# A change to a kernel

A Trainium2 kernel in Tile for eight cores. Each change is traced through the code before it is run; then its result is given, and at the end why.

## The inputs

From the reference program:

~~~python
D_MODEL = 1024
BATCH = 1
SEQ = 1024
DEPTH = 1
HEAD_DIM = 64
GRID_W = 64
NA_HEADS = 8
NA_KH_MAX = 8
NA_KW = 16
NA_QCB = NA_KW
NA_SPAN = 2 * NA_KW
SW_HEADS = 8
SW_KV_HEADS = 2
SW_WINDOW = 128
SW_BLOCK = 128
T5_BUCKETS = 32
T5_MAX_DIST = 128
FFN_HIDDEN = -(-8 * D_MODEL // (3 * 256)) * 256
A_W = NA_HEADS * HEAD_DIM
B_QW = SW_HEADS * HEAD_DIM
B_KVW = SW_KV_HEADS * HEAD_DIM
IN_WIDTHS = [A_W, A_W, A_W, B_QW, B_KVW, B_KVW, D_MODEL, D_MODEL]
IN_WIDTH = sum(IN_WIDTHS)
IN_SPLITS = list(np.cumsum(IN_WIDTHS)[:-1])
RMS_EPS = 1e-6
NEG_INF = -1e30
kernel_name = "hybrid_natten_swa_gated_encoder_block"
_drawn_inputs = setup_float32
def setup_float32(seed: int = 0) -> dict:
    key = jax.random.key(0)
    ks = jax.random.split(key, 18)
    f32 = jnp.float32
    def w(k, shape, fan_in):
        return jax.random.normal(k, shape, f32) * fan_in ** -0.5
    def gain(k, shape):
        return 1.0 + 0.05 * jax.random.normal(k, shape, f32)
    return {
        "x": jax.random.normal(ks[0], (BATCH, SEQ, D_MODEL), f32),
        "norm_mix": gain(ks[1], (DEPTH, D_MODEL)),
        "w_in": w(ks[2], (DEPTH, D_MODEL, IN_WIDTH), D_MODEL),
        "q_norm_a": gain(ks[3], (DEPTH, HEAD_DIM)),
        "k_norm_a": gain(ks[4], (DEPTH, HEAD_DIM)),
        "rpb_a": 0.1 * jax.random.normal(ks[5], (DEPTH, 2 * NA_KH_MAX - 1, 2 * NA_KW - 1, NA_HEADS), f32),
        "q_norm_b": gain(ks[6], (DEPTH, HEAD_DIM)),
        "k_norm_b": gain(ks[7], (DEPTH, HEAD_DIM)),
        "sink_b": 1.0 + 0.5 * jax.random.normal(ks[8], (DEPTH, SW_HEADS), f32),
        "t5_table": 0.1 * jax.random.normal(ks[9], (T5_BUCKETS, SW_HEADS), f32),
        "w_branch_a": w(ks[10], (DEPTH, A_W, D_MODEL), A_W),
        "w_branch_b": w(ks[11], (DEPTH, B_QW, D_MODEL), B_QW),
        "w_out": w(ks[12], (DEPTH, D_MODEL, D_MODEL), D_MODEL),
        "norm_ffn": gain(ks[13], (DEPTH, D_MODEL)),
        "w_gate": w(ks[14], (DEPTH, D_MODEL, FFN_HIDDEN), D_MODEL),
        "w_up": w(ks[15], (DEPTH, D_MODEL, FFN_HIDDEN), D_MODEL),
        "w_down": w(ks[16], (DEPTH, FFN_HIDDEN, D_MODEL), FFN_HIDDEN),
    }
def setup_float32(seed=0):
    import zlib
    import numpy as np
    out = dict(_drawn_inputs(seed))
    spreads = {}
    factors = {'norm_mix': 5.489,
     'q_norm_a': 8.0,
     'k_norm_a': 8.0,
     'rpb_a': 6.878,
     'q_norm_b': 8.0,
     'k_norm_b': 8.0,
     'sink_b': 8.0,
     't5_table': 8.0,
     'norm_ffn': 6.508}
    for name, (base, spread) in spreads.items():
        noise = np.random.default_rng([zlib.crc32(name.encode()), seed]).standard_normal(out[name].shape)
        drawn = base * np.exp(spread * noise) if base else spread * noise
        out[name] = __import__('jax').numpy.asarray(drawn.astype(out[name].dtype))
    for name, factor in factors.items():
        out[name] = (out[name] * factor).astype(out[name].dtype)
    return out
def setup_inputs():
    return {k: jnp.asarray(v).astype(jnp.bfloat16) for k, v in setup_float32(0).items()}
~~~

## The kernel

This version passes the check below. Lines that stand in the diff are not repeated here, as marked.

~~~python
import numpy as np
import ml_dtypes
import concourse.bass as bass
from concourse import mybir
BF = mybir.dt.bfloat16
F16 = mybir.dt.float16
F32 = mybir.dt.float32
AF = mybir.ActivationFunctionType
ALU = mybir.AluOpType
AX = mybir.AxisListType
ALL = ("core_a", "core_b", "hbm")
GROUPS = [list(range(8))]
NEG = -1e30
EPS = 1e-6
SPAN = [0, 8, 24, 32]
TYPE = [0, 1, 1, 2]
def input_shard_spec():
    return {
        "rpb_a": (None, None, None, ALL),
        "sink_b": (None, ALL),
        "t5_table": (None, ALL),
    }
def _t5_onehot():
    rel = np.arange(-128, 129)
    half, max_exact = 16, 8
    ret = (rel > 0).astype(np.int32) * half
    n = np.abs(rel)
    large = max_exact + (np.log(np.maximum(n, 1) / max_exact) / np.log(128 / max_exact) * (half - max_exact)).astype(np.int32)
    large = np.minimum(large, half - 1)
    bucket = ret + np.where(n < max_exact, n, large)
    oh = np.zeros((32, 512), np.float32)
    mask = np.full((1, 512), NEG, np.float32)
    for i, b in enumerate(bucket):
        oh[b, 127 + i] = 1.0
        mask[0, 127 + i] = 0.0
    return oh.astype(ml_dtypes.bfloat16), mask
def kernel(tc, ins, outs):
    nc = tc.nc
    pid = nc.partition_id()
    out = outs[0][0]
    x = ins["x"][0]
    w_in = ins["w_in"][0]
    onehot_np, mask_np = _t5_onehot()
    c_onehot = nc.inline_tensor(onehot_np, name="c_onehot")
# ... lines 45 to 158 stand in the diff
        for i in range(4):
            t_ = rp.tile([128, 2, 1024], BF, tag="ring", bufs=NRING, name="wab")
            nc.sync.dma_start(out=t_[0:64], in_=wba_v[:, 2 * i:2 * i + 2])
            nc.sync.dma_start(out=t_[64:128], in_=wbb_v[:, 2 * i:2 * i + 2])
# ... lines 163 to 203 stand in the diff
            nc.scalar.activation(sq[:], pj[:, 0:256], AF.Square)
# ... lines 205 to 226 stand in the diff
                                         start=True, stop=True)
# ... lines 228 to 317 stand in the diff
                    nc.tensor.matmul(pa_[:, i], lhsT=wab[r // 2][0:64, r % 2, c * 128:(c + 1) * 128], rhs=orecv[0:64, r], start=(r == 0), stop=(r == 7))
# ... lines 319 to 332 stand in the diff
            junk = wp.tile([128, 1024], BF, tag="junk", bufs=1, name="junk")
            nc.scalar.activation(junk[:, 0:512], x2[:, hf * 512:(hf + 1) * 512], AF.Square, accum_out=ss2[:, hf:hf + 1])
# ... lines 335 to 379 stand in the diff
~~~

## The check

Each version is built for the chip and then run in the instruction-level simulator with its race detector on. The run must end, and the outputs must be finite and agree with the reference within bounds. A version can fail by a data race, a semaphore race, a deadlock, NaN or inf, wrong values, a read of memory that it has not written, or a refusal by the build. The simulator fills memory that was never written with NaN and refuses most reads of bytes that still belong to an earlier tile. Tile gives a tile its slot at its first write; tiles of one tag take their slots in the order in which the code first writes them, while other ready work may be reordered; a deadlock over slots is found when the kernel is built.

## Change 1, to the kernel above

~~~diff
--- before.py
+++ after.py
@@ -45,114 +45,106 @@
     c_mask = nc.inline_tensor(mask_np, name="c_mask")
     c_neg = nc.inline_tensor(np.full((16, 3 * 15 * 32), NEG, np.float32).astype(ml_dtypes.bfloat16), name="c_neg")
     c_ident = nc.inline_tensor(np.eye(128, dtype=np.float16), name="c_ident")
-    c_flip = nc.inline_tensor(np.eye(128)[::-1].astype(ml_dtypes.bfloat16), name="c_flip")
     sel_np = np.zeros((2, 64, 4, 2, 32), np.float32)
     for j in range(4):
         for r in range(2):
             for c in range(32):
                 sel_np[r, SPAN[j] + c, j, r, c] = 1.0
-    c_sel = nc.inline_tensor(sel_np.reshape(128, 256).astype(ml_dtypes.bfloat16), name="c_sel")
+    cb_np = np.concatenate([np.eye(128), np.eye(128)[::-1], sel_np.reshape(128, 256)], axis=1)
+    c_b = nc.inline_tensor(cb_np.astype(ml_dtypes.bfloat16), name="c_b")
     rskew = nc.dram_tensor("rskew", [3, 16, 15, 32], BF)
     tbrow = nc.dram_tensor("tbrow", [1, 512], BF)
     with tc.sbuf_pool(name="const", bufs=1) as cp, \
          tc.sbuf_pool(name="work", bufs=2) as wp, \
          tc.sbuf_pool(name="ring", bufs=1) as rp, \
          tc.psum_pool(name="ps", bufs=1) as pp:
-        def psA(dt=F32, shape=(128, 512)):
-            return pp.tile(list(shape), dt, tag="pa", bufs=3, name="pa")
-        def psB(dt=F32, shape=(128, 512)):
-            return pp.tile(list(shape), dt, tag="pb", bufs=3, name="pb")
-        def psC(dt=F32, shape=(128, 512)):
-            return pp.tile(list(shape), dt, tag="pc", bufs=2, name="pc")
+        def ps(tag, shape=(128, 512), dt=F32):
+            return pp.tile(list(shape), dt, tag=tag, bufs=2, name="ps_" + tag)
+        nc.scalar.preload_act_table_set("natural_log_exp_and_others")
+        cb = cp.tile([128, 512], BF, name="cb")
+        nc.scalar.dma_start(out=cb[:], in_=c_b[:, :])
+        identb, flip, sel = cb[:, 0:128], cb[:, 128:256], cb[:, 256:512].rearrange("p (j c) -> p j c", j=4)
         ident = cp.tile([128, 128], F16, name="ident")
         nc.scalar.dma_start(out=ident[:], in_=c_ident[:, :])
-        sel = cp.tile([128, 4, 64], BF, name="sel")
-        nc.scalar.dma_start(out=sel[:].rearrange("p j c -> p (j c)"), in_=c_sel[:, :])
         g_mix = cp.tile([128, 8], BF, name="g_mix")
         nc.scalar.dma_start(out=g_mix[:], in_=ins["norm_mix"][0].rearrange("(k p) -> p k", p=128))
-        rpb = ins["rpb_a"]
-        rt = rpb[0, 0:1, 0:1, 0:1]
-        nc.gpsimd.dma_start(out=rskew.ap().rearrange("a b c d -> (a b c d)").rearrange("(p f) -> p f", p=16), in_=c_neg[:, :])
-        def src(off, ap):
-            return bass.AP(tensor=rt.tensor, offset=rt.offset + off, ap=ap)
-        def dst(off, ap):
-            t = rskew.ap()
-            return bass.AP(tensor=t.tensor, offset=off, ap=ap)
-        TS = 16 * 480
-        nc.gpsimd.dma_start(out=dst(TS, [[481, 16], [32, 15], [1, 16]]), in_=src(7, [[0, 16], [31, 15], [1, 16]]))
-        nc.gpsimd.dma_start(out=dst(8 * 480, [[481, 8], [32, 15], [1, 16]]), in_=src(7, [[0, 8], [31, 15], [1, 16]]))
-        nc.gpsimd.dma_start(out=dst(2 * TS + 8, [[481, 9], [32, 15], [1, 16]]), in_=src(7, [[0, 9], [31, 15], [1, 16]]))
-        for c in range(8):
-            nc.gpsimd.dma_start(out=dst(c * 480, [[32, 15], [1, 16]]), in_=src(15 - c, [[31, 15], [1, 16]]))
-        for c in range(9, 16):
-            nc.gpsimd.dma_start(out=dst(2 * TS + c * 480 + 16, [[32, 15], [1, 16]]), in_=src(15 - c, [[31, 15], [1, 16]]))
-        xs = []
-        def load_x(t):
-            xt = wp.tile([128, 1024], BF, tag="x", bufs=4, name="xt")
-            nc.sync.dma_start(out=xt[:], in_=x[t * 128:(t + 1) * 128, :])
-            xs.append(xt)
+        xs = [wp.tile([128, 1024], BF, tag="x", bufs=8, name="xt") for _ in range(8)]
         wq = cp.tile([128, 8, 384], BF, name="wq")
         wv = w_in.rearrange("(k p) c -> p k c", p=128)
-        load_x(0)
-        load_x(1)
+        def load_x(t):
+            nc.sync.dma_start(out=xs[t][:], in_=x[t * 128:(t + 1) * 128, :])
         kv = pid // 4
+        for t in range(3):
+            load_x(t)
         for i, off in ((0, pid * 64), (2, pid * 64 + 512), (1, pid * 64 + 1536), (3, kv * 64 + 2048), (4, kv * 64 + 2176), (5, pid * 64 + 1024)):
             nc.sync.dma_start(out=wq[:, :, i * 64:(i + 1) * 64], in_=wv[:, :, bass.ds(off, 64)])
-        for t in range(2, 8):
+        for t in range(3, 8):
             load_x(t)
-        eps1 = cp.tile([128, 1], F32, name="eps1")
-        nc.vector.memset(eps1[:], EPS)
-        eps64 = cp.tile([128, 1], F32, name="eps64")
-        nc.vector.memset(eps64[:], 64 * EPS)
-        gains = cp.tile([128, 2], BF, name="gains")
-        for i, (n, p0) in enumerate((("q_norm_a", 0), ("k_norm_a", 0), ("q_norm_b", 64), ("k_norm_b", 64))):
-            nc.scalar.dma_start(out=gains[p0:p0 + 64, i % 2:i % 2 + 1], in_=ins[n][0].rearrange("(p o) -> p o", o=1))
-        gain = cp.tile([128, 2], F32, name="gain")
-        nc.vector.tensor_copy(gain[:, 0:1], gains[:, 0:1])
-        nc.vector.tensor_scalar(out=gain[:, 1:2], in0=gains[:, 1:2], scalar1=8.0, scalar2=None, op0=ALU.mult)
-        g_ffn = cp.tile([128, 8], BF, name="g_ffn")
-        nc.scalar.dma_start(out=g_ffn[:], in_=ins["norm_ffn"][0].rearrange("(k p) -> p k", p=128))
-        sink = cp.tile([128, 1], BF, name="sink")
-        nc.scalar.dma_start(out=sink[:], in_=ins["sink_b"][0:1, 0:1].to_broadcast([128, 1]))
-        sinkf = cp.tile([128, 1], F32, name="sinkf")
-        nc.vector.tensor_copy(sinkf[:], sink[:])
+        x_own = cp.tile([128, 1024], BF, name="x_own")
+        nc.sync.dma_start(out=x_own[:], in_=x[bass.ds(pid * 128, 128), :])
         t5 = cp.tile([32, 1], BF, name="t5")
         nc.scalar.dma_start(out=t5[:], in_=ins["t5_table"][:, :])
         onehot = cp.tile([32, 512], BF, name="onehot")
         nc.scalar.dma_start(out=onehot[:], in_=c_onehot[:, :])
         mask = cp.tile([1, 512], F32, name="mask")
         nc.scalar.dma_start(out=mask[:], in_=c_mask[:, :])
-        bias_a = cp.tile([128, 2, 3, 384], BF, name="bias_a")
-        nc.gpsimd.memset(bias_a[:], NEG)
+        gains = cp.tile([128, 2], BF, name="gains")
+        for i, (n, p0) in enumerate((("q_norm_a", 0), ("k_norm_a", 0), ("q_norm_b", 64), ("k_norm_b", 64))):
+            nc.scalar.dma_start(out=gains[p0:p0 + 64, i % 2:i % 2 + 1], in_=ins[n][0].rearrange("(p o) -> p o", o=1))
+        sink = cp.tile([128, 1], BF, name="sink")
+        nc.scalar.dma_start(out=sink[:], in_=ins["sink_b"][0:1, 0:1].to_broadcast([128, 1]))
+        g_ffn = cp.tile([128, 8], BF, name="g_ffn")
+        nc.scalar.dma_start(out=g_ffn[:], in_=ins["norm_ffn"][0].rearrange("(k p) -> p k", p=128))
+        rt = ins["rpb_a"][0, 0:1, 0:1, 0:1]
+        nc.gpsimd.dma_start(out=rskew.ap().rearrange("a b c d -> (a b c d)").rearrange("(p f) -> p f", p=16), in_=c_neg[:, :])
+        def src(off, ap):
+            return bass.AP(tensor=rt.tensor, offset=rt.offset + off, ap=ap)
+        def dst(off, ap):
+            return bass.AP(tensor=rskew.ap().tensor, offset=off, ap=ap)
+        TS = 16 * 480
+        nc.gpsimd.dma_start(out=dst(TS, [[481, 16], [32, 15], [1, 16]]), in_=src(7, [[0, 16], [31, 15], [1, 16]]))
+        nc.gpsimd.dma_start(out=dst(8 * 480, [[481, 8], [32, 15], [1, 16]]), in_=src(7, [[0, 8], [31, 15], [1, 16]]))
+        nc.gpsimd.dma_start(out=dst(2 * TS + 8, [[481, 9], [32, 15], [1, 16]]), in_=src(7, [[0, 9], [31, 15], [1, 16]]))
+        nc.gpsimd.dma_start(out=dst(0, [[32, 15], [480, 8], [1, 16]]), in_=src(15, [[31, 15], [-1, 8], [1, 16]]))
+        nc.gpsimd.dma_start(out=dst(2 * TS + 9 * 480 + 16, [[32, 15], [480, 7], [1, 16]]), in_=src(6, [[31, 15], [-1, 7], [1, 16]]))
+        eps1 = cp.tile([128, 1], F32, name="eps1")
+        nc.vector.memset(eps1[:], EPS)
+        bias_r = cp.tile([128, 2, 3, 384], BF, name="bias_r")
+        nc.vector.memset(bias_r[:], NEG)
+        gain = cp.tile([128, 2], F32, name="gain")
+        nc.vector.tensor_scalar(out=gain[:, 0:1], in0=gains[:, 0:1], scalar1=-1.0, scalar2=None, op0=ALU.mult)
+        nc.vector.tensor_scalar(out=gain[:, 1:2], in0=gains[:, 1:2], scalar1=8.0, scalar2=None, op0=ALU.mult)
+        nsink = cp.tile([128, 1], F32, name="nsink")
+        nc.vector.tensor_scalar(out=nsink[:], in0=sink[:], scalar1=-1.0, scalar2=None, op0=ALU.mult)
         for r in range(16):
             g, rs = r // 8, min(max(r - 4, 0), 8)
-            kr0 = 4 * g
-            c0 = (rs - kr0) * 32
+            c0 = (rs - 4 * g) * 32
             p0 = (r - 8 * g) * 16
-            nc.gpsimd.dma_start(out=bias_a[p0:p0 + 16, g, :, c0:c0 + 256],
+            nc.gpsimd.dma_start(out=bias_r[p0:p0 + 16, g, :, c0:c0 + 256],
                                 in_=dst((rs - r + 7) * 32, [[480, 16], [TS, 3], [1, 256]]))
-        tb_ps = psC()
+        bias_a = cp.tile([128, 2, 3, 384], BF, name="bias_a")
+        for g in range(2):
+            nc.gpsimd.tensor_scalar(out=bias_a[:, g], in0=bias_r[:, g], scalar1=-1.0, scalar2=None, op0=ALU.mult)
+        tb_ps = ps("o")
         nc.tensor.matmul(tb_ps[0:1, :], lhsT=t5[:], rhs=onehot[:], start=True, stop=True)
         tb_sb = cp.tile([1, 512], BF, name="tb_sb")
         nc.vector.tensor_tensor(out=tb_sb[:], in0=tb_ps[0:1, :], in1=mask[:], op=ALU.add)
         nc.scalar.dma_start(out=tbrow[:, :], in_=tb_sb[:])
         bias_f = cp.tile([128, 384], BF, name="bias_f")
-        tbt = tbrow.ap()
-        nc.scalar.dma_start(out=bias_f[:], in_=bass.AP(tensor=tbt.tensor, offset=0, ap=[[1, 128], [1, 384]]))
-        flip = cp.tile([128, 128], BF, name="flip")
-        nc.scalar.dma_start(out=flip[:], in_=c_flip[:, :])
-        bb_ps = psC()
-        nc.tensor.matmul(bb_ps[:, 0:384], lhsT=flip[:], rhs=bias_f[:], start=True, stop=True)
+        nc.scalar.dma_start(out=bias_f[:], in_=bass.AP(tensor=tbrow.ap().tensor, offset=0, ap=[[1, 128], [1, 384]]))
         bias_b = cp.tile([128, 384], BF, name="bias_b")
-        nc.vector.tensor_copy(bias_b[:], bb_ps[:, 0:384])
+        sb_mid = [cp.tile([128, 385], F32, name=f"sb_mid{i}") for i in range(3)]
+        sb_end = [cp.tile([128, 257], F32, name=f"sb_end{i}") for i in range(2)]
+        for s in sb_mid:
+            nc.gpsimd.tensor_copy(s[:, 384:385], nsink[:])
+        for s in sb_end:
+            nc.gpsimd.tensor_copy(s[:, 256:257], nsink[:])
         NRING = 22
         def ring(shape, src_ap, name):
             t_ = rp.tile(shape, BF, tag="ring", bufs=NRING, name=name)
             nc.sync.dma_start(out=t_[:], in_=src_ap)
             return t_
         wgate_in = [ring([128, 8, 256], wv[:, :, 2304 + h * 256:2304 + (h + 1) * 256], "wgi") for h in range(8)]
-        x_own = cp.tile([128, 1024], BF, name="x_own")
-        nc.sync.dma_start(out=x_own[:], in_=x[bass.ds(pid * 128, 128), :])
         wab = []
         wba_v = ins["w_branch_a"][0].rearrange("(h d) n -> d h n", d=64)
         wbb_v = ins["w_branch_b"][0].rearrange("(h d) n -> d h n", d=64)
@@ -163,41 +155,52 @@
             wab.append(t_)
         wo_v = ins["w_out"][0].rearrange("(k p) n -> p k n", p=128)
         wo = [ring([128, 2, 1024], wo_v[:, 2 * i:2 * i + 2], "wo") for i in range(4)]
-        ffn_w = []
         wg_v = ins["w_gate"][0].rearrange("(k p) n -> p k n", p=128)
         wu_v = ins["w_up"][0].rearrange("(k p) n -> p k n", p=128)
         wd_v = ins["w_down"][0].rearrange("(k p) n -> p k n", p=128)
+        ffn_w = []
         for j in range(11):
             gt = ring([128, 8, 256], wg_v[:, :, j * 256:(j + 1) * 256], "gt")
             ut = ring([128, 8, 256], wu_v[:, :, j * 256:(j + 1) * 256], "ut")
-            dt_ = ring([128, 2, 1024], wd_v[:, 2 * j:2 * j + 2, :], "dt_")
-            ffn_w.append((gt, ut, dt_))
+            ffn_w.append((gt, ut))
+        dn_w = []
+        for hf in range(2):
+            for i in range(0, 22, 4):
+                n = min(4, 22 - i)
+                dn_w.append(ring([128, n, 512], wd_v[:, i:i + n, hf * 512:(hf + 1) * 512], "dn"))
         wg16 = cp.tile([128, 8, 384], F16, name="wg16")
-        for i in range(6):
-            nc.vector.tensor_tensor(out=wg16[:, :, i * 64:(i + 1) * 64], in0=wq[:, :, i * 64:(i + 1) * 64],
-                                    in1=g_mix[:].unsqueeze(2).to_broadcast([128, 8, 64]), op=ALU.mult)
-        hT = cp.tile([128, 8, 8, 128], F16, tag="big", name="hT")
+        for k in range(8):
+            nc.vector.tensor_scalar(out=wg16[:, k], in0=wq[:, k], scalar1=g_mix[:, k:k + 1], scalar2=None, op0=ALU.mult)
+        hT = cp.tile([128, 8, 8, 128], BF, name="hT")
         qT = cp.tile([128, 1024], F16, name="qT")
         kT = cp.tile([128, 1024], F16, name="kT")
         qv = qT[0:64].rearrange("p (g j r c) -> p g j r c", g=2, j=4, r=8)
+        kvw = kT[0:64].rearrange("p (r c) -> p r c", c=64)
         v_a = cp.tile([128, 4, 4, 64], BF, name="v_a")
         v_t = cp.tile([128, 8, 128], BF, name="v_t")
-        for t in range(8):
-            xt = xs[t]
+        stat = {}
+        def norm_stats(xt, name):
             junk = wp.tile([128, 1024], BF, tag="junk", bufs=1, name="junk")
             ss = wp.tile([128, 1], F32, tag="ss", bufs=4, name="ss")
             nc.scalar.activation(junk[:], xt[:], AF.Square, accum_out=ss[:])
-            rx = wp.tile([128, 1], F32, tag="rx", bufs=4, name="rx")
-            nc.scalar.activation(rx[:], ss[:], AF.Sqrt, bias=eps1[:], scale=1.0 / 1024)
-            nc.vector.reciprocal(rx[:], rx[:])
-            h = wp.tile([128, 1024], F16, tag="h", bufs=2, name="h")
-            nc.vector.tensor_scalar(out=h[:], in0=xt[:], scalar1=rx[:], scalar2=None, op0=ALU.mult)
-            tp = psB(F16, (128, 8, 128))
+            rx = wp.tile([128, 1], F32, tag="rx", bufs=10, name="rx")
+            nc.scalar.activation(rx[:], ss[:], AF.Ln, bias=eps1[:], scale=1.0 / 1024)
+            nc.scalar.activation(rx[:], rx[:], AF.Exp, scale=-0.5)
+            return ss, rx
+        def st_x(t):
+            ss, rx = norm_stats(xs[t], "x")
+            ev = wp.tile([128, 1], F32, tag="ev", bufs=4, name="ev")
+            nc.vector.tensor_scalar(out=ev[:], in0=ss[:], scalar1=64 * EPS / 1024, scalar2=64 * EPS * EPS, op0=ALU.mult, op1=ALU.add)
+            stat[t] = (rx, ev)
+            tp = ps("tp", (128, 8, 128), BF)
             for k in range(8):
-                nc.tensor.transpose(tp[:, k], h[:, k * 128:(k + 1) * 128], ident[:])
-            nc.vector.tensor_copy(hT[:, t, 0:4], tp[:, 0:4])
-            nc.scalar.copy(hT[:, t, 4:8], tp[:, 4:8])
-            pj = psA()
+                nc.tensor.transpose(tp[:, k], xs[t][:, k * 128:(k + 1) * 128], identb)
+            nc.vector.tensor_copy(hT[:, t, 0:5], tp[:, 0:5])
+            nc.scalar.copy(hT[:, t, 5:8], tp[:, 5:8])
+        qks = {}
+        def st_proj(t):
+            rx, ev = stat[t]
+            pj = ps("pj")
             for k in range(8):
                 nc.tensor.matmul(pj[:, 0:384], lhsT=hT[:, t, k], rhs=wg16[:, k], start=(k == 0), stop=(k == 7))
             sq = wp.tile([128, 256], F32, tag="sq", bufs=2, name="sq")
@@ -205,22 +208,25 @@
             sr = wp.tile([128, 4], F32, tag="sr", bufs=2, name="sr")
             nc.vector.tensor_reduce(out=sr[:], in_=sq[:].rearrange("p (h d) -> p h d", d=64), axis=AX.X, op=ALU.add)
             rr = wp.tile([128, 4], F32, tag="rr", bufs=2, name="rr")
-            nc.scalar.activation(rr[:], sr[:], AF.Sqrt, bias=eps64[:])
-            nc.vector.reciprocal(rr[:], rr[:])
-            qk = wp.tile([128, 256], F16, tag="qk", bufs=2, name="qk")
+            nc.scalar.activation(rr[:], sr[:], AF.Ln, bias=ev[:])
+            nc.scalar.activation(rr[:], rr[:], AF.Exp, scale=-0.5)
+            nc.scalar.activation(v_t[:, t], pj[:, 256:384], AF.Copy, scale=rx[:])
+            qk = wp.tile([128, 256], F16, tag="qk", bufs=3, name="qk")
             nc.vector.tensor_tensor(out=qk[:].rearrange("p (h d) -> p h d", d=64), in0=pj[:, 0:256].rearrange("p (h d) -> p h d", d=64),
                                     in1=rr[:].unsqueeze(2).to_broadcast([128, 4, 64]), op=ALU.mult)
-            nc.scalar.copy(v_t[:, t], pj[:, 256:384])
-            tq = psB(F16, (128, 2, 128))
+            qks[t] = qk
+        def st_qk(t):
+            qk = qks[t]
+            tq = ps("tp", (128, 2, 128), F16)
             nc.tensor.transpose(tq[:, 0], qk[:, 0:128], ident[:])
             nc.tensor.transpose(tq[:, 1], qk[:, 128:256], ident[:])
+            nc.vector.tensor_scalar(out=kT[:, t * 128:(t + 1) * 128], in0=tq[:, 1], scalar1=gain[:, 1:2], scalar2=None, op0=ALU.mult)
             nc.vector.tensor_scalar(out=qT[64:128, t * 128:(t + 1) * 128], in0=tq[64:128, 0], scalar1=gain[64:128, 0:1], scalar2=None, op0=ALU.mult)
             nc.vector.tensor_scalar(out=qv[:, t // 4, :, 2 * (t % 4):2 * (t % 4) + 2, :], in0=tq[0:64, 0].rearrange("p (r j c) -> p j r c", r=2, j=4),
                                     scalar1=gain[0:64, 0:1], scalar2=None, op0=ALU.mult)
-            nc.vector.tensor_scalar(out=kT[:, t * 128:(t + 1) * 128], in0=tq[:, 1], scalar1=gain[:, 1:2], scalar2=None, op0=ALU.mult)
             if t % 2 == 1:
                 G = t // 2
-                pv = psC()
+                pv = ps("o")
                 for j in range(4):
                     for r2 in range(2):
                         nc.tensor.matmul(pv[r2 * 64:(r2 + 1) * 64, j * 64:(j + 1) * 64], lhsT=sel[:, j], rhs=v_t[:, 2 * G + r2, 64:128],
@@ -228,90 +234,133 @@
                 nc.scalar.copy(v_a[:, G], pv[:, 0:256].rearrange("p (j d) -> p j d", d=64))
         OT = cp.tile([128, 8, 128], BF, name="OT")
         OTf = OT[:].rearrange("p s t -> p (s t)")
-        def softmax_tail(s_ap, m, n, nkeys):
-            nm = wp.tile([128, 1], F32, tag="nm", bufs=4, name="nm")
-            nc.vector.tensor_scalar(out=nm[:], in0=m[:], scalar1=-1.0, scalar2=None, op0=ALU.mult)
+        blk = {}
+        def st_score(kind, n):
+            s_ps = ps("s")
+            m = wp.tile([128, 1], F32, tag="m", bufs=4, name="m")
+            if kind == "a":
+                g, j = n // 4, n % 4
+                nk = 352 if g == 0 else 384
+                ne = nk
+                nc.tensor.matmul(s_ps[:, 0:nk], lhsT=qT[0:64, n * 128:(n + 1) * 128],
+                                 rhs=kvw[:, 4 * g:4 * g + nk // 32, SPAN[j]:SPAN[j] + 32], start=True, stop=True)
+                s = wp.tile([128, 384], F32, tag="s", bufs=3, name="s")
+                bias, init = bias_a[:, g, TYPE[j], 0:nk], 1e30
+                vs = [v_a[0:min(128, nk - c * 128), g + c, j] for c in range(3)]
+            else:
+                lo, hi = max(0, n - 1), min(8, n + 2)
+                nk = (hi - lo) * 128
+                ne = nk + 1
+                b0 = (lo - n + 1) * 128
+                nc.tensor.matmul(s_ps[:, 0:nk], lhsT=qT[64:128, n * 128:(n + 1) * 128], rhs=kT[64:128, lo * 128:hi * 128], start=True, stop=True)
+                s = sb_end[n // 7] if n in (0, 7) else sb_mid[n % 3]
+                bias, init = bias_b[:, b0:b0 + nk], nsink[:]
+                vs = [v_t[:, lo + c, 0:64] for c in range(hi - lo)]
+            nc.vector.tensor_tensor_reduce(out=s[:, 0:nk], in0=s_ps[:, 0:nk], in1=bias, scale=1.0, scalar=init,
+                                           op0=ALU.add, op1=ALU.min, accum_out=m[:])
             p = wp.tile([128, 385], F16, tag="p", bufs=3, name="p")
             sm = wp.tile([128, 1], F32, tag="sm", bufs=4, name="sm")
-            nc.scalar.activation(p[:, 0:n], s_ap, AF.Exp, bias=nm[:], accum_out=sm[:])
+            nc.scalar.activation(p[:, 0:ne], s[:, 0:ne], AF.Exp, bias=m[:], scale=-1.0, accum_out=sm[:])
             rs = wp.tile([128, 1], F32, tag="rs", bufs=4, name="rs")
             nc.vector.reciprocal(rs[:], sm[:])
             pn = wp.tile([128, 384], F16, tag="pn", bufs=3, name="pn")
-            nc.vector.tensor_scalar(out=pn[:, 0:nkeys], in0=p[:, 0:nkeys], scalar1=rs[:], scalar2=0.5, op0=ALU.mult, op1=ALU.mult)
-            return pn
-        def transpose_p(pn, nk):
-            tp = psB(F16, (128, 3, 128))
-            nch = (nk + 127) // 128
-            for c in range(nch):
+            nc.vector.tensor_scalar(out=pn[:, 0:nk], in0=p[:, 0:nk], scalar1=rs[:], scalar2=None, op0=ALU.mult)
+            blk[kind, n] = [pn, nk, vs]
+        def st_pt(kind, n):
+            pn, nk, vs = blk[kind, n]
+            tp = ps("tp", (128, 3, 128), F16)
+            pT = wp.tile([128, 3, 128], F16, tag="pT", bufs=3, name="pT")
+            full, w = nk // 128, nk % 128
+            for c in range((nk + 127) // 128):
+                cw = min(128, nk - c * 128)
+                nc.tensor.transpose(tp[0:cw, c], pn[:, c * 128:c * 128 + cw], ident[:])
+            nc.scalar.copy(pT[:, 0:full], tp[:, 0:full])
+            if w:
+                nc.vector.tensor_copy(pT[0:w, full], tp[0:w, full])
+            blk[kind, n].append(pT)
+        o_of = {}
+        def st_o(kind, n):
+            pn, nk, vs, pT = blk[kind, n]
+            h = n // 4
+            if n % 4 == 0:
+                o_of[kind] = ps("o")
+            o = o_of[kind][0:64] if kind == "a" else o_of[kind][64:128]
+            for c, v in enumerate(vs):
                 w = min(128, nk - c * 128)
-                nc.tensor.transpose(tp[0:w, c], pn[:, c * 128:c * 128 + w], ident[:])
-            pT = wp.tile([128, 3, 128], F16, tag="pT", bufs=3, name="pT")
-            full = nk // 128
-            nc.vector.tensor_copy(pT[:, 0:full], tp[:, 0:full])
-            if nk % 128:
-                w = nk % 128
-                nc.vector.tensor_copy(pT[0:w, full], tp[0:w, full])
-            return pT
-        kvw = kT[0:64].rearrange("p (r c) -> p r c", c=64)
-        for g in range(2):
-            nk = 352 if g == 0 else 384
-            o_ps = psC()
-            for j in range(4):
-                s_ps = psA()
-                nc.tensor.matmul(s_ps[:, 0:nk], lhsT=qT[0:64, (g * 4 + j) * 128:(g * 4 + j + 1) * 128],
-                                 rhs=kvw[:, 4 * g:4 * g + nk // 32, SPAN[j]:SPAN[j] + 32], start=True, stop=True)
-                s = wp.tile([128, 384], F32, tag="s", bufs=3, name="s")
-                m = wp.tile([128, 1], F32, tag="m", bufs=4, name="m")
-                nc.vector.tensor_tensor_reduce(out=s[:, 0:nk], in0=s_ps[:, 0:nk], in1=bias_a[:, g, TYPE[j], 0:nk], scale=1.0,
-                                               scalar=NEG, op0=ALU.add, op1=ALU.max, accum_out=m[:])
-                pn = softmax_tail(s[:, 0:nk], m, nk, nk)
-                pT = transpose_p(pn, nk)
-                for c in range(3):
-                    w = min(128, nk - c * 128)
-                    nc.tensor.matmul(o_ps[0:64, j * 128:(j + 1) * 128], lhsT=v_a[0:w, g + c, j], rhs=pT[0:w, c],
-                                     start=(c == 0), stop=(c == 2))
-            nc.vector.tensor_copy(OTf[0:64, g * 512:(g + 1) * 512].rearrange("p (r j c) -> p j r c", r=8, j=4),
-                                  o_ps[0:64].rearrange("p (j r c) -> p j r c", j=4, r=8))
-        for half in range(2):
-            o_ps = psC()
-            for b in range(4):
-                n = half * 4 + b
-                lo, hi = max(0, n - 1), min(8, n + 2)
-                nk = (hi - lo) * 128
-                b0 = (lo - n + 1) * 128
-                s_ps = psA()
-                nc.tensor.matmul(s_ps[:, 0:nk], lhsT=qT[64:128, n * 128:(n + 1) * 128], rhs=kT[64:128, lo * 128:hi * 128], start=True, stop=True)
-                s = wp.tile([128, 385], F32, tag="sb", bufs=3, name="sb")
-                m = wp.tile([128, 1], F32, tag="m", bufs=4, name="m")
-                nc.vector.tensor_tensor_reduce(out=s[:, 0:nk], in0=s_ps[:, 0:nk], in1=bias_b[:, b0:b0 + nk], scale=1.0,
-                                               scalar=sinkf[:], op0=ALU.add, op1=ALU.max, accum_out=m[:])
-                nc.vector.tensor_copy(s[:, nk:nk + 1], sinkf[:])
-                pn = softmax_tail(s[:, 0:nk + 1], m, nk + 1, nk)
-                pT = transpose_p(pn, nk)
-                for c in range(hi - lo):
-                    nc.tensor.matmul(o_ps[64:128, b * 128:(b + 1) * 128], lhsT=v_t[:, lo + c, 0:64], rhs=pT[:, c],
-                                     start=(c == 0), stop=(c == hi - lo - 1))
-            nc.vector.tensor_copy(OTf[64:128, half * 512:(half + 1) * 512], o_ps[64:128])
+                nc.tensor.matmul(o[:, (n % 4) * 128:(n % 4 + 1) * 128], lhsT=v, rhs=pT[0:w, c], start=(c == 0), stop=(c == len(vs) - 1))
+            if n % 4 == 3:
+                if kind == "a":
+                    nc.vector.tensor_copy(OTf[0:64, h * 512:(h + 1) * 512].rearrange("p (r j c) -> p j r c", r=8, j=4),
+                                          o.rearrange("p (j r c) -> p j r c", j=4, r=8))
+                else:
+                    nc.scalar.copy(OTf[64:128, h * 512:(h + 1) * 512], o)
         hTo = cp.tile([128, 8, 128], BF, name="hTo")
-        nc.vector.tensor_tensor(out=hTo[:], in0=hT[:, bass.ds(pid, 1)].rearrange("p o k t -> p (o k) t"),
-                                in1=g_mix[:].unsqueeze(2).to_broadcast([128, 8, 128]), op=ALU.mult)
-        tg = cp.tile([128, 16, 128], F16, name="tg")
-        for q4 in range(4):
-            gp = psA(F32, (128, 4, 128))
-            for i in range(4):
-                c = q4 * 4 + i
-                for k in range(8):
-                    nc.tensor.matmul(gp[:, i], lhsT=wgate_in[c // 2][:, k, (c % 2) * 128:(c % 2) * 128 + 128], rhs=hTo[:, k], start=(k == 0), stop=(k == 7))
-            nc.scalar.activation(tg[:, q4 * 4:(q4 + 1) * 4], gp[:], AF.Tanh, scale=0.5)
+        eg = cp.tile([128, 16, 128], F32, name="eg")
+        gp_of = {}
+        def st_own():
+            _, rx = norm_stats(x_own, "own")
+            ho = cp.tile([128, 1024], F16, name="ho")
+            nc.gpsimd.tensor_scalar(out=ho[:], in0=x_own[:], scalar1=rx[:], scalar2=None, op0=ALU.mult)
+            tp = ps("tp", (128, 8, 128), F16)
+            for k in range(8):
+                nc.tensor.transpose(tp[:, k], ho[:, k * 128:(k + 1) * 128], ident[:])
+            nc.vector.tensor_tensor(out=hTo[:], in0=tp[:], in1=g_mix[:].unsqueeze(2).to_broadcast([128, 8, 128]), op=ALU.mult)
+        def st_gate(c):
+            if c % 4 == 0:
+                gp_of[0] = ps("pj", (128, 4, 128))
+            for k in range(8):
+                nc.tensor.matmul(gp_of[0][:, c % 4], lhsT=wgate_in[c // 2][:, k, (c % 2) * 128:(c % 2) * 128 + 128], rhs=hTo[:, k], start=(k == 0), stop=(k == 7))
+            if c % 4 == 3:
+                nc.scalar.activation(eg[:, c - 3:c + 1], gp_of[0][:], AF.Exp, scale=-1.0)
+                nc.gpsimd.tensor_scalar(out=eg[:, c - 3:c + 1], in0=eg[:, c - 3:c + 1], scalar1=1.0, scalar2=None, op0=ALU.add)
+        queue = []
+        done = [0, 0]
+        def push(kind, n):
+            queue.append((kind, n))
+            st_score(kind, n)
+            if len(queue) >= 2:
+                st_pt(*queue[-2])
+            if len(queue) >= 3:
+                st_o(*queue[-3])
+        st_x(0)
+        for t in range(1, 8):
+            st_x(t)
+            st_proj(t - 1)
+            if t == 2:
+                bb_ps = ps("o")
+                nc.tensor.matmul(bb_ps[:, 0:384], lhsT=flip, rhs=bias_f[:], start=True, stop=True)
+                nc.vector.tensor_scalar(out=bias_b[:], in0=bb_ps[:, 0:384], scalar1=-1.0, scalar2=None, op0=ALU.mult)
+            if t >= 2:
+                st_qk(t - 2)
+            if t >= 4:
+                push("b", t - 4)
+        st_own()
+        st_proj(7)
+        st_qk(6)
+        push("a", 0)
+        st_gate(0)
+        push("a", 1)
+        st_qk(7)
+        order = [("a", 2), ("a", 3), ("b", 4), ("b", 5), ("b", 6), ("b", 7), ("a", 4), ("a", 5), ("a", 6), ("a", 7)]
+        for i, (kd, n) in enumerate(order):
+            st_gate(i + 1)
+            push(kd, n)
+        st_pt(*queue[-1])
+        st_o(*queue[-2])
+        st_gate(11)
+        st_o(*queue[-1])
+        for c in range(12, 16):
+            st_gate(c)
         orecv = cp.tile([128, 8, 128], BF, name="orecv")
         with tc.collective(replica_groups=GROUPS, shared_outs=[orecv[:]], sems=1) as cc:
             (recv,) = cc.sems
             inc = cc.remote_dma_broadcast_einops(orecv[:], OT[:], remote_sem=recv, rearrange="R p S t -> S p R t")
             cc.wait_inc(recv, inc, acquire=[orecv[:]])
         yT = cp.tile([128, 8, 128], BF, name="yT")
+        f = lambda a: a.rearrange("p i t -> p (i t)")
         for hf in range(2):
-            pa_ = psA(F32, (128, 4, 128))
-            pb_ = psB(F32, (128, 4, 128))
+            pa_ = ps("pj", (128, 4, 128))
+            pb_ = ps("s", (128, 4, 128))
             for i in range(4):
                 c = hf * 4 + i
                 for r in range(8):
@@ -319,14 +368,13 @@
                     nc.tensor.matmul(pb_[:, i], lhsT=wab[r // 2][64:128, r % 2, c * 128:(c + 1) * 128], rhs=orecv[64:128, r], start=(r == 0), stop=(r == 7))
             ya = wp.tile([128, 4, 128], F32, tag="ya", bufs=2, name="ya")
             yb = wp.tile([128, 4, 128], F32, tag="yb", bufs=2, name="yb")
-            f = lambda a: a.rearrange("p i t -> p (i t)")
-            nc.vector.scalar_tensor_tensor(out=f(ya[:]), in0=f(tg[:, hf * 4:hf * 4 + 4]), scalar=1.0, in1=f(pa_[:]), op0=ALU.add, op1=ALU.mult)
-            nc.vector.scalar_tensor_tensor(out=f(yb[:]), in0=f(tg[:, 8 + hf * 4:12 + hf * 4]), scalar=1.0, in1=f(pb_[:]), op0=ALU.add, op1=ALU.mult)
+            nc.vector.tensor_tensor(out=f(ya[:]), in0=f(pa_[:]), in1=f(eg[:, hf * 4:hf * 4 + 4]), op=ALU.divide)
+            nc.vector.tensor_tensor(out=f(yb[:]), in0=f(pb_[:]), in1=f(eg[:, 8 + hf * 4:12 + hf * 4]), op=ALU.divide)
             nc.vector.tensor_tensor(out=f(yT[:, hf * 4:hf * 4 + 4]), in0=f(ya[:]), in1=f(yb[:]), op=ALU.add)
         x2 = cp.tile([128, 1024], F32, name="x2")
         ss2 = cp.tile([128, 2], F32, name="ss2")
         for hf in range(2):
-            po = psC()
+            po = ps("o")
             for k in range(8):
                 nc.tensor.matmul(po[:], lhsT=yT[:, k], rhs=wo[k // 2][:, k % 2, hf * 512:(hf + 1) * 512], start=(k == 0), stop=(k == 7))
             nc.vector.tensor_tensor(out=x2[:, hf * 512:(hf + 1) * 512], in0=po[:], in1=x_own[:, hf * 512:(hf + 1) * 512], op=ALU.add)
@@ -335,45 +383,36 @@
         s2 = cp.tile([128, 1], F32, name="s2")
         nc.vector.tensor_tensor(out=s2[:], in0=ss2[:, 0:1], in1=ss2[:, 1:2], op=ALU.add)
         r2 = cp.tile([128, 1], F32, name="r2")
-        nc.scalar.activation(r2[:], s2[:], AF.Sqrt, bias=eps1[:], scale=1.0 / 1024)
-        nc.vector.reciprocal(r2[:], r2[:])
+        nc.scalar.activation(r2[:], s2[:], AF.Ln, bias=eps1[:], scale=1.0 / 1024)
+        nc.scalar.activation(r2[:], r2[:], AF.Exp, scale=-0.5)
         h2 = cp.tile([128, 1024], F16, name="h2")
         nc.vector.tensor_scalar(out=h2[:], in0=x2[:], scalar1=r2[:], scalar2=None, op0=ALU.mult)
-        tp = psB(F16, (128, 8, 128))
+        tp = ps("tp", (128, 8, 128), F16)
         for k in range(8):
             nc.tensor.transpose(tp[:, k], h2[:, k * 128:(k + 1) * 128], ident[:])
         h2T = cp.tile([128, 8, 128], BF, name="h2T")
         nc.vector.tensor_tensor(out=h2T[:], in0=tp[:], in1=g_ffn[:].unsqueeze(2).to_broadcast([128, 8, 128]), op=ALU.mult)
-        acc = [psC(), psC()]
         us = []
-        def gate_up(j):
-            gt, ut, _ = ffn_w[j]
-            ps = psA(F32, (128, 4, 128))
-            for wi, wt in enumerate((gt, ut)):
+        for j in range(11):
+            pg = ps("pj" if j % 2 else "s", (128, 4, 128))
+            for wi, wt in enumerate(ffn_w[j]):
                 for i in range(2):
                     for k in range(8):
-                        nc.tensor.matmul(ps[:, wi * 2 + i], lhsT=wt[:, k, i * 128:(i + 1) * 128], rhs=h2T[:, k], start=(k == 0), stop=(k == 7))
+                        nc.tensor.matmul(pg[:, wi * 2 + i], lhsT=wt[:, k, i * 128:(i + 1) * 128], rhs=h2T[:, k], start=(k == 0), stop=(k == 7))
             sl = wp.tile([128, 2, 128], F32, tag="sl", bufs=2, name="sl")
-            nc.scalar.activation(sl[:], ps[:, 0:2], AF.Silu)
-            u = wp.tile([128, 2, 128], BF, tag="u", bufs=3, name="u")
-            nc.vector.tensor_tensor(out=u[:], in0=ps[:, 2:4], in1=sl[:], op=ALU.mult)
+            nc.scalar.activation(sl[:], pg[:, 0:2], AF.Silu)
+            u = cp.tile([128, 2, 128], BF, name=f"u{j}")
+            nc.vector.tensor_tensor(out=u[:], in0=pg[:, 2:4], in1=sl[:], op=ALU.mult)
             us.append(u)
-        def down(j):
-            for i in range(2):
-                for hf in range(2):
-                    nc.tensor.matmul(acc[hf][:], lhsT=us[j][:, i], rhs=ffn_w[j][2][:, i, hf * 512:(hf + 1) * 512],
-                                     start=(j == 0 and i == 0), stop=(j == 10 and i == 1))
-        for j in range(11):
-            gate_up(j)
-            if j:
-                down(j - 1)
-        down(10)
-        res = cp.tile([128, 1024], BF, name="res")
         for hf in range(2):
-            nc.vector.tensor_tensor(out=res[:, hf * 512:(hf + 1) * 512], in0=acc[hf][:], in1=x2[:, hf * 512:(hf + 1) * 512], op=ALU.add)
-        every = cp.tile([128, 8, 1024], BF, tag="big", name="every")
-        with tc.collective(replica_groups=GROUPS, shared_outs=[every[:]], sems=1) as cc:
-            (recv,) = cc.sems
-            inc = cc.remote_dma_broadcast_einops(every[:], res[:], remote_sem=recv, repeat="R p f -> S p R f")
-            cc.wait_inc(recv, inc, acquire=[every[:]])
-        nc.scalar.dma_start(out=out.rearrange("(r p) f -> p r f", p=128), in_=every[:])
+            acc = ps("o")
+            for i in range(22):
+                nc.tensor.matmul(acc[:], lhsT=us[i // 2][:, i % 2], rhs=dn_w[hf * 6 + i // 4][:, i % 4], start=(i == 0), stop=(i == 21))
+            res = cp.tile([128, 512], BF, name=f"res{hf}")
+            nc.vector.tensor_tensor(out=res[:], in0=acc[:], in1=x2[:, hf * 512:(hf + 1) * 512], op=ALU.add)
+            every = cp.tile([128, 8, 512], BF, name=f"every{hf}")
+            with tc.collective(replica_groups=GROUPS, shared_outs=[every[:]], sems=1) as cc:
+                (recv,) = cc.sems
+                inc = cc.remote_dma_broadcast_einops(every[:], res[:], remote_sem=recv, repeat="R p f -> S p R f")
+                cc.wait_inc(recv, inc, acquire=[every[:]])
+            nc.scalar.dma_start(out=out.rearrange("(r p) f -> p r f", p=128)[:, :, hf * 512:(hf + 1) * 512], in_=every[:])
~~~

### Trace

1. The diff, hunk by hunk.
   - Constants: `cb` joins `c_ident`, flip and sel. PSUM tags become `pj`, `s`, `tp`, `o`, each `bufs=2`. An activation table preload is added.
   - Loads: `xs` gets `bufs=8` (was 4). `x_own` loads earlier. `rskew` column copies merge into two DMAs.
   - Bias: `bias_r` is new beside `bias_a`, with signs negated. `sb_mid` (3) and `sb_end` (2) are new const tiles.
   - Weights: the ring keeps `NRING = 22`. The down weights become `dn` tiles.
   - Projection: raw `x` is transposed into `hT` BF, which loses `tag="big"`. Statistics go through `Ln` and `Exp`.
   - Attention: pipelined `st_score`, `st_pt`, `st_o`. New `ho`; `eg` F32 replaces `tg` F16.
   - Tail: 11 `u{j}` const tiles, two `res`, two `every`, two broadcasts.

2. PSUM. Does each tile fit one bank, and do 8 banks suffice? `ps("tp", (128, 8, 128), BF)` is 1024 x 2 = 2048 bytes, and `(128, 4, 128)` F32 is 2048 bytes. Four tags with two buffers each make exactly 8 banks. This closes.

3. Could tag `o` block, with two slots shared by `pv` and long-lived `o_of` tiles?
   - `o_of["b"]` is first written in the third push (t = 6) and is emptied when `st_o("b", 3)` runs, in `push("a", 1)`. In between only the `pv` of `st_qk(5)` takes the other slot, and its own copy frees it.
   - `st_qk(7)` then writes its `pv`, and `push("a", 2)` starts `o_of["a"]`, which is emptied by `push("b", 5)` through `st_o("a", 3)`.
   - `push("b", 6)` opens the next `b` half. Never more than two are live, and each is freed by a copy already written, so no cycle shows.

4. Are the attention sources written before use?
   - `push("b", 0)` at t = 4 reads `kT` tiles 0 and 1; `st_qk(2)` has just run.
   - `push("a", 0)` reads key rows 0 to 10, which is tokens up to 703 (tile 5), after `st_qk(6)`. Block `b` 6 reads tile 7, after `st_qk(7)`.
   - Column 384 of `sb_mid` and column 256 of `sb_end` receive `nsink`; n = 0 and n = 7 have nk = 256, the others 384. The extra column is written under the right name.

5. Does the algebra hold?
   - Query gain is -1, biases are negated, and the reduction is `ALU.min` with init `nsink` or 1e30, so m is minus the maximum. `AF.Exp` with `scale=-1.0, bias=m` gives exp(score - max).
   - `ev` = 64·EPS·(ss/1024 + EPS), which is 64·EPS divided by rx squared. This matches the removed `eps64` on normalised rows.
   - The gate was (tanh(g/2) + 1) x 0.5, the 0.5 sitting in `pn`. Dividing by 1 + exp(-g) is the same function with the 0.5 removed. The values close.

6. The merged `rskew` DMAs: offset 15 with step -1 over 8 columns reads 15 - c for c = 0 to 7. Offset 6 over 7 columns reads 15 - c for c = 9 to 15. Destination steps of 480 match the removed loops.

7. Ring order: 8 `wgi`, 4 `wab`, 4 `wo`, 22 gate/up, 12 `dn`. Consumption follows this order, so each reused slot belongs to an earlier consumer.

8. SBUF space: does the grown set fit? Tiles of one tag share `bufs` slots; every separate const name keeps its own. First, const bytes per partition after the change:
   - `cb` 1024, `ident` 256, `wq` 6144, `x_own` 2048, `onehot` 1024, `mask` 2048: 12544.
   - `bias_r` 4608, `bias_a` 4608, `tb_sb` 1024, `bias_f` 768, `bias_b` 768: 11776, running 24320.
   - `sb_mid` 3 x 1540 = 4620, `sb_end` 2 x 1028 = 2056, `wg16` 6144, `hT` 16384: 29204, running 53524.
   - `qT`, `kT`, `v_a`, `v_t`, `OT`, `hTo` at 2048 each: 12288, running 65812.
   - `eg` 8192, `ho` 2048, `orecv` 2048, `yT` 2048, `x2` 4096, `h2` 2048, `h2T` 2048: 22528, running 88340.
   - `u` 11 x 512 = 5632, `res` 2048, `every` 2 x 8192 = 16384: 24064, giving 112404 before small tiles and padding.

9. Work and ring bytes.
   - Work: `x` 16384, `junk` 2048, `sq` 2048, `qk` 1536, `s` 4608, `p` 2310, `pn` 2304, `pT` 2304, `ya` 4096, `yb` 4096, `sl` 2048: 43782.
   - Ring: 22 x 4096 = 90112.
   - Total: 112404 + 43782 + 90112 = 246298 bytes, without padding and scalars.

10. Against the limit. The Trainium skill's SBUF page gives 224 KiB active per partition (229376 bytes), about 208 KiB (212992) usable after the descriptor scratch. The total exceeds even the physical figure by about 16900 bytes. As a check on the method, the old kernel: const about 72700, work about 45400, ring 90112, together about 208200 plus small tiles, just under about 212,800. So the count agrees with the version that passes.

11. Could the growth be shared away? The growth is `x` +8192, loss of the `hT`/`every` sharing through `tag="big"` +16384, `eg` +4096, `bias_r` +4608, `u` +4096, `ho` +2048, the score tiles +2056, `qk` +512, less `h` 4096: about 37900. No new line gives these tiles a common tag, all three pools stay open for the whole kernel, and `NRING` is not lowered. The overflow stands.

12. Weighing. Steps 2 to 7 close on the printed lines. The space overflow does not depend on any schedule and is met when slots are placed, before anything runs. The forecast is a refusal by the build for lack of SBUF space.

Verdict before the run: the build refuses it (chance of passing: 6 in 100).

### Result

The version was refused by the build.

~~~text
ValueError: Not enough space for pool "ring" with 88 kb per partition, max_allocated=0 in MemoryType.SB. There was 53.6875 kb per partition left
Pool allocated at kernel.py:68
~~~

## Trying a fix

Steps 10 to 12 found this shortage. The 22 slots of 4096 bytes are the message's 88 kb for pool "ring", against 53.6875 kb left. Lowering `NRING` to 13 asks for 52 kb and keeps every tile and stage that the change added.

~~~diff
--- before.py
+++ after.py
@@ -140,5 +140,5 @@
         for s in sb_end:
             nc.gpsimd.tensor_copy(s[:, 256:257], nsink[:])
-        NRING = 22
+        NRING = 13
         def ring(shape, src_ap, name):
             t_ = rp.tile(shape, BF, tag="ring", bufs=NRING, name=name)
~~~

The ring then leaves 1.6875 kb free. The new risk is a slot deadlock. Loads and consumers keep one order: eight `wgi`, four `wab`, four `wo`, gate and up pairs, then `dn`. The largest group held together is the four `wab`, or six `dn` tiles at most, below 13. Early gates need only `wgi` tiles already loaded. A race or wrong value hidden by the refusal, as in the negative-step source or new broadcasts, remains possible. Chance of passing: 80 in 100.

The patched version stopped with an error in the simulator.

~~~text
concourse.bass_interp.WorkerFailure: Worker process crashed during simulation: 1 (exit code 1), 2 (exit code 1), 3 (exit code 1), 4 (exit code 1), 5 (exit code 1), 6 (exit code 1), 7 (exit code 1), 8 (exit code 1)
Worker 1 raised NotImplementedError: DVE TensorTensor wait:S[Pool_88]>=9 out=[dt.float32@ya_1295_set:[[512, 128], [1, 512]]] in=[dt.float32@ps_pj_1229_set:[[512, 128], [1, 512]], dt.float32@eg_332_set:[[2048, 128], [1, 512]]] op=AluOpType.divide  update:S[DVE_88]++1 layer=timed_kernel: divide has no VectorE implementation on trn2 (neuron-cc rejects it); use GpSimd
(The other workers' errors are in this exception's `raised`, and on stderr.)
~~~

### A second try, on top of the first

The run shows that the first fault is gone: the build finished, and a second fault of the change, hidden by it, now shows. Worker 1's message names a VectorE TensorTensor from `ps_pj` and `eg` into `ya` with `divide`, which has no VectorE implementation on trn2. That is the new `ya` line. The `yb` line has the same operation and would stop next. GpSimd, which the message suggests, does not serve here: the Trainium skill's PSUM page says that it cannot access PSUM, where `pa_` and `pb_` lie. The repair chosen here supplies a quotient from supported operations. `nc.vector.reciprocal` is already used on `sm`; placed in `st_gate` after the addition of 1.0, it turns each finished quarter of `eg` into 1/(1 + exp(-g)) once. Both tail lines then multiply.

~~~diff
--- before.py
+++ after.py
@@ -314,4 +314,5 @@
                 nc.scalar.activation(eg[:, c - 3:c + 1], gp_of[0][:], AF.Exp, scale=-1.0)
                 nc.gpsimd.tensor_scalar(out=eg[:, c - 3:c + 1], in0=eg[:, c - 3:c + 1], scalar1=1.0, scalar2=None, op0=ALU.add)
+                nc.vector.reciprocal(eg[:, c - 3:c + 1], eg[:, c - 3:c + 1])
         queue = []
         done = [0, 0]
@@ -369,6 +370,6 @@
             ya = wp.tile([128, 4, 128], F32, tag="ya", bufs=2, name="ya")
             yb = wp.tile([128, 4, 128], F32, tag="yb", bufs=2, name="yb")
-            nc.vector.tensor_tensor(out=f(ya[:]), in0=f(pa_[:]), in1=f(eg[:, hf * 4:hf * 4 + 4]), op=ALU.divide)
-            nc.vector.tensor_tensor(out=f(yb[:]), in0=f(pb_[:]), in1=f(eg[:, 8 + hf * 4:12 + hf * 4]), op=ALU.divide)
+            nc.vector.tensor_tensor(out=f(ya[:]), in0=f(pa_[:]), in1=f(eg[:, hf * 4:hf * 4 + 4]), op=ALU.mult)
+            nc.vector.tensor_tensor(out=f(yb[:]), in0=f(pb_[:]), in1=f(eg[:, 8 + hf * 4:12 + hf * 4]), op=ALU.mult)
             nc.vector.tensor_tensor(out=f(yT[:, hf * 4:hf * 4 + 4]), in0=f(ya[:]), in1=f(yb[:]), op=ALU.add)
         x2 = cp.tile([128, 1024], F32, name="x2")
~~~

Four reciprocals cover all 16 slices of `eg`, and no printed line keeps `ALU.divide`. The reciprocal is in place, takes no space and waits for the GpSimd addition through the tile. Its float32 result times the PSUM value gives the same gate within rounding. The stop came before the output projection, the feed-forward part and the two final broadcasts, so a fault there may still be hidden, but those lines trace correctly. Chance of passing: 84 in 100.

The patched version passed the check.

The run confirms that 13 ring slots and multiplication by the reciprocal of `eg` pass together; the patched version was not run on a chip. The run of the first try already showed that 13 slots let the build finish. The patch cures both faults. It gives up nine of the 22 ring slots, so fewer weight tiles can be loaded ahead than before the change. Both division lines, `ya` and `yb`, are mended.

## Why change 1 failed

SBUF pools opened in one `with` add up, and in them each tag, or each name where no tag is given, keeps its own slots. The build's message states the rule that a pool must fit what is left; the usable size is the skill page's. Before the change, `tag="big"` and smaller tiles kept the sum just inside.

The second fault has its own rule, stated by the simulator's message: VectorE on trn2 has no divide in a TensorTensor. The earlier gate, `Tanh` followed by add and multiply, did not need one.

On a chip. The build refuses this version, so no program exists and nothing reaches a chip.

The trace in hindsight. The forecast was right. Steps 8 to 10 decided it: const 112404, work 43782 and ring 90112 recount to 246298 bytes, about 33,500 over about 212,800. The message's shortage is 35136; the remaining bytes, about 1,700, fit the small tiles and padding that step 9 left out. The old kernel recounts to 72704 + 45330 + 90112 = 208146, as step 10 says.

Step 1 misdescribes `cb`: it joins a second, BF identity with flip and sel, while `c_ident` still fills the separate F16 tile `ident`, as step 8 counts it. Step 11's listed growth recounts to 37896; the full difference of the large tiles is 38152, the other 256 being the second identity in `cb`.

Step 5 holds as algebra, but it did not ask whether VectorE has the division. Step 12's reading that steps 2 to 7 close therefore missed a fault that the refusal hid. The patched version keeps the lines that steps 2, 3, 4 and 6 read, and passed. Step 7's order also served with 13 slots.

To carry over. When a change adds const names, raises `bufs` or drops a shared tag while the pools stay open together, add up all SBUF pools per partition against the usable SBUF, and check the count on the version that passes. Where it also swaps an operation, check that the engine has the new one, not only that the algebra agrees.
